# A change to a kernel

A Trainium2 kernel in raw Bass. Each change is traced through the code before it is run; then its result is given, and at the end why.

## The inputs

From the reference program:

~~~python
D_MODEL = 1024
BATCH = 1
SEQ = 2048
DEPTH = 1
DEC_BATCH = 8
DEC_SEQ = 4
PAST_LEN = 16384
PAGE_SIZE = 128
MIX_W = D_MODEL
H_GLA = 4
DV_GLA = MIX_W // 2 // H_GLA
DK_GLA = DV_GLA // 2
GLA_RANK = 16
GLA_TAU = 16.0
H_GDN = 4
DK_GDN = MIX_W // 2 // H_GDN
DV_GDN = DK_GDN
GDN_CONV_W = 4
D_FF = ((8 * D_MODEL // 3) + 127) // 128 * 128
FFN_CONV_W = 3
CHUNK = 32
EPS = 1e-6
GLA_QK = H_GLA * DK_GLA
GLA_V = H_GLA * DV_GLA
GDN_QK = H_GDN * DK_GDN
GDN_V = H_GDN * DV_GDN
GDN_CONV_C = 2 * GDN_QK + GDN_V
IN_SIZES = [GLA_QK, GLA_QK, GLA_V, GLA_V, GLA_RANK, GDN_CONV_C, GDN_V, H_GDN, H_GDN]
N_IN = sum(IN_SIZES)
IN_IDX = list(np.cumsum(IN_SIZES)[:-1].tolist())
kernel_name = "hymba_gla_gdn_convffn_step"
_drawn_inputs = setup_inputs
def setup_inputs(seed: int = 0) -> dict:
    key = jax.random.key(seed)
    ks = jax.random.split(key, 24)
    nrm = jax.random.normal
    f32 = jnp.float32
    dt_min, dt_max = 0.001, 0.1
    dt0 = jnp.exp(jax.random.uniform(ks[13], (DEPTH, H_GDN), f32) * (np.log(dt_max) - np.log(dt_min)) + np.log(dt_min))
    return {
        "x_prompt": nrm(ks[0], (BATCH, SEQ, D_MODEL), f32),
        "x_sample": nrm(ks[1], (DEC_BATCH, DEC_SEQ, D_MODEL), f32),
        "state_gla": 0.3 * nrm(ks[2], (DEPTH, DEC_BATCH, H_GLA, DK_GLA, DV_GLA), f32),
        "state_gdn": 0.1 * nrm(ks[3], (DEPTH, DEC_BATCH, H_GDN, DK_GDN, DV_GDN), f32),
        "state_gdn_conv": nrm(ks[4], (DEPTH, DEC_BATCH, GDN_CONV_W - 1, GDN_CONV_C), f32),
        "state_ffn_conv": nrm(ks[5], (DEPTH, DEC_BATCH, FFN_CONV_W - 1, 2 * D_FF), f32),
        "norm1_g": 1.0 + 0.02 * nrm(ks[6], (DEPTH, D_MODEL), f32),
        "w_in": nrm(ks[7], (DEPTH, D_MODEL, N_IN), f32) * D_MODEL ** -0.5,
        "gla_w_a2": nrm(ks[8], (DEPTH, GLA_RANK, GLA_QK), f32) * GLA_RANK ** -0.5,
        "gla_b_a": 0.1 * nrm(ks[9], (DEPTH, GLA_QK), f32),
        "gla_norm_g": 1.0 + 0.02 * nrm(ks[10], (DEPTH, DV_GLA), f32),
        "gdn_conv_w": nrm(ks[11], (DEPTH, GDN_CONV_W, GDN_CONV_C), f32) * GDN_CONV_W ** -0.5,
        "gdn_a_log": jnp.log(jax.random.uniform(ks[12], (DEPTH, H_GDN), f32, 1.0, 16.0)),
        "gdn_dt_bias": dt0 + jnp.log(-jnp.expm1(-dt0)),
        "gdn_norm_g": 1.0 + 0.02 * nrm(ks[14], (DEPTH, DV_GDN), f32),
        "w_out": nrm(ks[15], (DEPTH, MIX_W, D_MODEL), f32) * MIX_W ** -0.5,
        "norm2_g": 1.0 + 0.02 * nrm(ks[16], (DEPTH, D_MODEL), f32),
        "w_up": nrm(ks[17], (DEPTH, D_MODEL, 2 * D_FF), f32) * D_MODEL ** -0.5,
        "ffn_conv_w": nrm(ks[18], (DEPTH, FFN_CONV_W, 2 * D_FF), f32) * FFN_CONV_W ** -0.5,
        "w_down": nrm(ks[19], (DEPTH, D_FF, D_MODEL), f32) * D_FF ** -0.5,
        "norm_f_g": 1.0 + 0.02 * nrm(ks[20], (D_MODEL,), f32),
    }
def setup_inputs(seed=0):
    import zlib
    import numpy as np
    out = dict(_drawn_inputs(seed))
    spreads = {}
    factors = {'gla_norm_g': 6.229, 'gdn_norm_g': 7.196, 'norm2_g': 2.864, 'norm_f_g': 2.95}
    for name, (base, spread) in spreads.items():
        noise = np.random.default_rng([zlib.crc32(name.encode()), seed]).standard_normal(out[name].shape)
        drawn = base * np.exp(spread * noise) if base else spread * noise
        out[name] = __import__('jax').numpy.asarray(drawn.astype(out[name].dtype))
    for name, factor in factors.items():
        out[name] = (out[name] * factor).astype(out[name].dtype)
    return out
~~~

## The kernel

This version passes the check below. Parts that the changes do not touch are left out, as marked.

~~~python
import math
from contextlib import ExitStack
from functools import partial
from itertools import product as every
import concourse.bass as bass
from concourse import mybir
F32 = mybir.dt.float32
I32 = mybir.dt.int32
ALU = mybir.AluOpType
ACT = mybir.ActivationFunctionType
AX_X = mybir.AxisListType.X
D = 1024
T = 2048
NB, TS = 8, 4
S = NB * TS
C = 128
TILES = T // C
KT = D // C
H = 4
DKA, DV = 64, 128
RANK = 16
QKV = 3 * H * DV
CT = QKV // C
# ... lines 24 to 26 left out
GW = NIN // GROUPS
O_QA, O_VA, O_GA, O_LOW, O_QKV, O_Z, O_BETA, O_DEC = 0, 512, 1024, 1536, 1552, 3088, 3600, 3604
# ... lines 29 to 31 left out
NL = len(SPANS)
SAMPLE_LEVELS = [NL - 2, NL - 1]
E_LAST, E_ZERO = NL, NL + 1
LN_AND_EXP = "natural_log_exp_and_others"
NE = NL + 2
ROUND = 3
# ... lines 38 to 41 left out
UW = T // 4 + S // 2
YT = TILES + 1
A_MQ_GLA, A_MV_GLA, A_TAPS, A_WU, A_X = 9216, 10240, 10752, 11588, 14080
# ... lines 45 to 50 stand in the diff
    cwt = arena[:, A_TAPS:A_TAPS + 2 * FT * 19].rearrange("p (c r) -> p c r", r=19)
    return xb, wu, cwt
def sample_states(arena):
    return [arena[:, at:at + n * NB * DV].rearrange("p (h b v) -> p h b v", h=n, b=NB) for at, n in ((0, 2), (4096, H))]
def mixers(nc, arena, s_states_out, x_prompt, x_sample, x_t, state_gla, state_gdn, state_conv, norm1_g, w_in, w_a2, b_a,
           gla_g, conv_w, a_log, dt_bias, gdn_g, w_out, norm2_g, resid, hn_t,
           gla_p, gdn_p, conv_p, conv_s, w_up, ffn_taps):
    with ExitStack() as ctx:
        def sb(name, shape, dt=F32):
            return ctx.enter_context(nc.sbuf_tensor(name, shape, dt))
        bank = [ctx.enter_context(nc.psum_tensor(f"mixer_bank{i}", [C, 512], F32)) for i in range(8)]
        w = arena[:, :].rearrange("p (k n) -> p k n", k=KT)
        ident = sb("ident", [C, C])
# ... lines 64 to 68 left out
        cols_s = sb("cols_s", [C, NB, S])
# ... lines 70 to 76 left out
        alog = sb("alog", [C, H])
        dtb = sb("dtb", [C, H])
        expa = sb("expa", [C, H])
# ... lines 80 to 85 left out
        yn = xr
        hs = yo[:, :].rearrange("p (k i) -> p k i", k=KT)
# ... lines 88 to 100 left out
        ex = sb("ex", [C, NE, 2, C])
# ... lines 102 to 104 left out
        q0 = sb("q0", [C, 2, C])
# ... lines 106 to 111 left out
        tbeta, dabs, dexp, dln, drel, gg, gcol, gend, nbeta, hbeta, egcol, begcol, gdist, gdec = (
# ... lines 113 to 116 left out
        cv = sb("cv", [C, CT, C])
        th = sb("th", [C, CT, C])
        th_s = xc[:, :, :].rearrange("p k i -> p (k i)")[:, 0:CT * S].rearrange("p (c i) -> p c i", c=CT)
        egrow = sb("egrow", [C, H, C])
# ... lines 121 to 137 left out
        taps = [v.rearrange("p h v -> p (h v)") for v in (osq[0], osq[1], ug[:, :, :])]
# ... lines 139 to 146 left out
        hs_gla, hs_gdn = sample_states(arena)
        mq_gdn = after_w(8192, H * NB * S, H, NB, S)
        mq_gla = after_w(A_MQ_GLA, H * NB * S, H, NB, S)
        mkf_gdn = after_w(2048, H * NB * S, H, NB, S)
        mk_gdn = arena[:, 2048:3072].rearrange("p (b v) -> p b v", b=NB)
# ... lines 152 to 157 left out
        uu_s = ltm[:, 0, :]
        kh_s = kh[:, 0, :]
# ... lines 160 to 171 left out
        s_consts_loaded = sem("consts_loaded")
# ... lines 173 to 177 left out
        s_expa_made = sem("expa_made")
# ... lines 179 to 185 left out
        s_turned = sem("turned")
# ... lines 187 to 229 left out
        s_egrow_made = sem("egrow_made")
# ... lines 231 to 234 left out
        s_dmin_made = sem("dmin_made")
# ... lines 236 to 239 left out
        s_kh_made = sem("kh_made")
# ... lines 241 to 254 left out
        s_og_done = sem("og_done")
        s_sg_done = sem("sg_done")
        s_sg_new = sem("sg_new")
        s_hk_done = sem("hk_done")
# ... lines 259 to 262 left out
        s_od_done = sem("od_done")
        s_sd_done = sem("sd_done")
        s_sd_scaled = sem("sd_scaled")
        s_sd_new = sem("sd_new")
# ... lines 267 to 281 left out
        s_y_half_turned = sem("y_half_turned")
        s_hs_half = sem("hs_half")
        s_y_turned = sem("y_turned")
        s_hs_made = sem("hs_made")
# ... lines 286 to 288 left out
        s_st_loaded = sem("st_loaded")
        s_masked_qk = sem("masked_qk")
        s_masked_kf = sem("masked_kf")
        s_masked_k = sem("masked_k")
        s_sg_scaled = sem("sg_scaled")
# ... lines 294 to 296 left out
        s_hs_cleared = sem("hs_cleared")
# ... lines 298 to 301 left out
        s_held = sem("held")
        s_sides_cleared = sem("sides_cleared")
        s_mv_made = sem("mv_made")
# ... lines 305 to 311 left out
        def heads(b):
            return bank[b][:, :].rearrange("p (h i) -> p h i", h=H)
        def which(t):
            return t if isinstance(t, int) else None
        def strip(b, h):
            return bank[b][S * h:S * h + S, 0:DV]
# ... lines 318 to 327 left out
        def level_out(a, l, e, N):
            n = N // 2 if l < NL else N
            c0 = 128 * (a % ROUND) if l < NL else 256
# ... lines 331 to 343 left out
        def _(sp):
# ... lines 345 to 437 left out
            for g in range(2):
                for half, part, slot in X_PARTS:
                    c0 = 2 * N0 * g + N0 * part
# ... lines 441 to 456 left out
            sp.wait_ge(s_sg_new, TILES)
            sp.wait_ge(s_sd_new, TILES)
# ... lines 459 to 472 left out
            for i in range(4, 16):
# ... lines 474 to 478 left out
                    sp.wait_ge(s_states_stored, 16 * (H + 1))
# ... lines 480 to 490 stand in the diff
            sp.wait_ge(s_states_stored, 16 * (H + 1))
# ... lines 492 to 495 left out
        def _(gp):
            gp.memset(ident[:, :], 0.0).then_inc(s_ident_made, 1)
# ... lines 498 to 537 left out
            def mixer(t, n, sample, out):
# ... lines 539 to 555 left out
                for a, l in enumerate(inv):
# ... lines 557 to 562 left out
                    if not turned_later:
                        if a >= 2:
                            gp.wait_ge(s_dx_done, base + a - 1)
                            gp.sem_inc(s_held, 1)
# ... lines 567 to 571 left out
            gp.memset(mq_gla[:, :, :, :], 0.0).then_inc(s_hs_cleared, 1)
# ... lines 573 to 580 left out
            difference(b[T2], b[B22], b[T1]).then_inc(s_early_step, 1)
            difference(b[T3], b[B22], b[T3]).then_inc(s_early_step, 1)
# ... lines 583 to 588 stand in the diff
            def project(m, part, N):
                g, quarter = divmod(part, 4)
                if part == 0:
                    pe.wait_ge(s_hn_out, m)
                if quarter == 0:
# ... lines 594 to 601 left out
                    if g == 5 and m >= 3:
                        pe.wait_ge(s_hs_made, m - 2)
# ... lines 604 to 608 left out
            def project_sample(part):
# ... lines 610 to 618 left out
                for g in range(4):
                    c0 = (4 * r + g) * GW
# ... lines 621 to 636 left out
            def project_sample_out(first, last):
                for i in range(first, last):
# ... lines 639 to 645 left out
                    for half in range(2):
                        r = slice(S * (2 * e + half), S * (2 * e + half) + S)
                        x = pe.matmul(bank[0][r, 0:256], mixt[k // H][:, k % H, 0:S],
                                      chunk[:, 256 * half:256 * half + 256], start=(k == 0), stop=(k == KT - 1))
                    x.then_inc(s_wo_used, 1)
            def y_turn(t, N, half):
                if half == 0:
# ... lines 653 to 659 stand in the diff
                if t is not 0:
# ... lines 661 to 668 left out
            def mixer(t, n, sample, fill, turn_y, following):
# ... lines 670 to 673 left out
                pe.wait_ge(s_sd_new, t)
                for p in range(3):
                    if p == 2:
                        pe.wait_ge(s_mix_out, 2 * t)
                    for g in range(4):
                        c0 = O_QKV + (4 * p + g) * C
# ... lines 680 to 704 left out
                half = (len(levels) + 1) // 2
# ... lines 706 to 742 left out
                def gla_out():
# ... lines 744 to 746 left out
                    pe.wait_ge(s_sg_new, t)
# ... lines 748 to 752 left out
                    x.then_inc(s_og_done, 1)
                def sample_gla_out(part):
                    if part == 0:
                        pe.wait_ge(s_ked_out, n)
                        pe.wait_ge(s_gla_loaded, 16 * H)
                        pe.wait_ge(s_masked_qk, 1)
# ... lines 759 to 762 left out
                    if part == 3:
                        pe.wait_ge(s_va_copied, n)
                        pe.wait_ge(s_at_level, (NL + 1) * t + len(levels) + 1)
                        for h in range(H):
# ... lines 767 to 774 stand in the diff
                for h in range(H):
                    x = pe.transpose(heads(3)[0:N, h, :], cv[:, 4 + h, 0:N], ident[:, :])
# ... lines 777 to 781 left out
                for h in range(H):
# ... lines 783 to 789 stand in the diff
                    for h in range(H):
                        x = pe.matmul(heads(2)[:, h, :], cv[:, 4 + h, :], hgdn[:, h, :], start=True, stop=True)
                    x.then_inc(s_hk_done, 1)
# ... lines 793 to 798 left out
                def turn_mixed(g):
                    pe.wait_ge(s_o_gated, 2 * t + g + 1)
                    if not sample and g == 0:
                        pe.wait_ge(s_sg_new, n)
# ... lines 803 to 805 left out
                def block_products(a, l, out, left, right, r, N):
# ... lines 807 to 810 left out
                    for b in range(0, N, width):
                        k = slice(b, b + width)
# ... lines 813 to 818 stand in the diff
                        turn_mixed(0)
# ... lines 820 to 823 left out
                    for h in range(H):
                        if a:
                            x = block_products(a, l, heads(5)[0:N, h], ltm[0:N, h], xi[0:N, h], 0, N)
# ... lines 827 to 832 stand in the diff
                        x.then_inc(s_xi_turned, 1)
                    if a == 1 and not sample:
                        turn_y(0)
# ... lines 836 to 863 left out
                    if a == 1 and not sample:
                        turn_y(1)
                        fill(24, 25)
                    if a or sample:
                        fill(23 + 2 * a, 24 + 2 * a)
# ... lines 869 to 884 stand in the diff
                for h in range(H):
                    x = pe.matmul(strip(2, h) if sample else heads(2)[:, h, :], xit[0:N, h, 0:N], vb[0:N, h, :],
                                  start=True, stop=True)
                x.then_inc(s_u_done, 1)
                fill(37, 38)
# ... lines 890 to 904 stand in the diff
                    turn_mixed(0)
# ... lines 906 to 919 left out
                x.then_inc(s_od_done, 1)
                fill(38, 40)
                if not sample:
# ... lines 923 to 949 stand in the diff
            for part in range(PARTS):
# ... lines 951 to 967 left out
            def fills(t, m, banks_free):
                def fill(i, j):
                    for part in range(i, j):
                        if part < 16 and part % 2 == 0:
                            if t is not None:
                                project_out(t, part // 2, C, banks_free)
                        elif m is not None:
                            (project_sample if m > TILES else partial(project, m, N=C))\
                                (part=part // 2 if part < 16 else part - 8)
                return fill
            def turn_y(t):
                def turn(half):
                    if t < TILES - 1:
                        pe.wait_ge(s_proj_out, GROUPS * (t + 1) + 3 + half)
                        y_turn(t, C, half)
                    elif half == 1:
                        pe.wait_ge(s_proj_out, GROUPS * (t + 1) + 8)
                        y_turn(t, C, 0)
                        y_turn(t, C, 1)
                return turn
# ... lines 988 to 1003 left out
        def _(act):
# ... lines 1005 to 1038 left out
            def mixer(t, n, sample, out, fill, front):
# ... lines 1040 to 1118 left out
                act.activation(tq[:, :, 0:N], cv[:, :, 0:N], ACT.Tanh, scale=0.5).then_inc(s_conv_tanh, 1)
                act.wait_ge(s_dmin_made, n)
                act.activation(dtt[0:N, :, 0:N], dtt[0:N, :, 0:N], ACT.Exp).then_inc(s_dtt_made, 1)
# ... lines 1122 to 1128 left out
                act.copy(ked[0:N, :], bank[6][0:N, 256:512]).then_inc(s_ked_out, 1)
# ... lines 1130 to 1136 left out
                def norm_k():
                    act.wait_ge(s_k_turned, n)
                    act.activation(ksq[0:N, :, :], heads(3)[0:N, :, :], ACT.Square).then_inc(s_k_squared, 1)
                    act.wait_ge(s_k_summed, n)
                    act.activation(kln[0:N, :], kss[0:N, :], ACT.Ln, bias=eps4[0:N, :]).then_inc(s_k_lned, 1)
                    act.wait_ge(s_k_lned, n)
                    act.wait_ge(s_beta_scaled, 2 * t)
                    act.activation(krr[0:N, :], kln[0:N, :], ACT.Exp, scale=-1.0)
# ... lines 1145 to 1152 stand in the diff
                    y_scaled(t, C)
                def inverse_rms(g, front):
                    act.wait_ge(s_o_summed, 2 * t + g + 1)
                    act.activation(o_lnm[0:N, g, :], o_ss[0:N, g, :], ACT.Ln, scale=1.0 / DV,
                                   bias=(eps, epsq)[g][0:N, :])\
                        .then_inc(s_o_lned, 1)
                    if front:
                        front(1)
                    act.wait_ge(s_o_lned, 2 * t + g + 1)
                    act.activation(o_rs[0:N, g, :], o_lnm[0:N, g, :], ACT.Exp, scale=-0.5)\
                        .then_inc(s_o_rsed, 1)
# ... lines 1164 to 1170 left out
                if not sample:
                    act.wait_ge(s_og_done, n)
# ... lines 1173 to 1178 left out
                for g in range(4, GROUPS - 1):
                    fill(g)
                if sample:
# ... lines 1182 to 1194 stand in the diff
                                   scale=gcols[:, g:g + 1])\
                        .then_inc(s_mix_out, 1)
                act.wait_ge(s_u_done, n)
                act.wait_ge(s_od_done, t)
                if sample:
# ... lines 1200 to 1202 left out
                    act.copy(uu_s, bank[2][:, 0:DV]).then_inc(s_us_out, 1)
# ... lines 1204 to 1206 left out
                act.wait_ge(s_od_done, n)
# ... lines 1208 to 1212 left out
                    act.wait_ge(s_masked_k, 1)
# ... lines 1214 to 1224 stand in the diff
            front_norm(2, C, range(3))
            def fills(n, m):
                def fill(g):
                    if g == 0:
                        act.wait_ge(s_turned, 5 * n)
                    if g == 1:
                        act.wait_ge(s_va_copied, n)
                    if g == 2:
                        act.wait_ge(s_gates_silu, 2 * n)
                    if g == 7:
                        act.wait_ge(s_d_rel, n)
                        act.wait_ge(s_gates_tanh, 3 * n)
                    evacuate(m, g, C)
                return fill
            def last_fill(g):
# ... lines 1240 to 1251 left out
                for i in range(4):
                    r, c0 = slice(S * i, S * i + S), (first + i) * GW
# ... lines 1254 to 1256 left out
            for t in range(1, TILES - 1):
                mixer(t, t + 1, False, True, fills(t + 1, t + 2),
                      lambda step, later=t + 3: front_norm(later, C, (step,)))
# ... lines 1260 to 1266 left out
        def _(dve):
# ... lines 1268 to 1272 left out
            def evacuate_out(t, e, N):
                dve.wait_ge(s_wo_used, 16 * (t - 1) + (16 if which(t) == YT else 8 * (e + 1)))
                if e == 0:
                    dve.wait_ge(s_hs_stored, 16 * t)
                    dve.wait_ge(s_xr_loaded, 16 * t)
                dve.sem_inc(s_held, 1)
                if which(t) == YT:
                    for half in range(2):
                        cols = slice(e * 512 + half * 256, e * 512 + half * 256 + 256)
                        r = S * (2 * e + half)
                        x = dve.tensor_tensor(yo[0:S, cols], bank[0][r:r + S, 0:256], xr[0:S, cols], ALU.add)
                    x.then_inc(s_out_out, 1)
                    return
                cols = slice(e * 512, e * 512 + 512)
                dve.tensor_tensor(yo[0:N, cols], bank[e if which(t) == TILES else 0][0:N, :], xr[0:N, cols], ALU.add)\
                    .then_inc(s_out_out, 1)
# ... lines 1289 to 1296 stand in the diff
                keep_y_half(t, N, 0)
                keep_y_half(t, N, 1)
            def mixer(t, n, sample, out, front):
# ... lines 1300 to 1305 left out
                dve.sem_inc(s_held, 1)
# ... lines 1307 to 1311 left out
                def turn_levels(first, last):
                    for a, l in list(enumerate(levels + [NL]))[first:last]:
                        dve.wait_ge(s_at_done, ROUNDS * t + a // ROUND + 1)
                        dve.wait_ge(s_at_level, (NL + 1) * t + a)
                        dve.sem_inc(s_held, 1)
# ... lines 1317 to 1406 left out
                half = (len(levels) + 1) // 2
# ... lines 1408 to 1440 left out
                dve.wait_ge(s_egrow_made, n)
# ... lines 1442 to 1446 left out
                x.then_inc(s_dmin_made, 1)
# ... lines 1448 to 1456 left out
                if sample:
                    turn_levels(0, len(levels))
                    evacuate_out(t, 0, C)
# ... lines 1460 to 1465 stand in the diff
                    .then_inc(s_lt_made, 1)
                dve.wait_ge(s_k_squared, n)
                dve.wait_ge(s_k_lned, t)
                dve.tensor_reduce(kss[0:N, :], ksq[0:N, :, :], AX_X, ALU.add).then_inc(s_k_summed, 1)
                dve.wait_ge(s_qk_done, n)
                dve.wait_ge(s_dti_made, n)
# ... lines 1472 to 1483 stand in the diff
                        .then_inc(s_kh_made, 1)
# ... lines 1485 to 1491 left out
                dve.tensor_tensor(vb[0:N, :, :], heads(4)[0:N, :, :],
                                  hbeta[0:N, :].unsqueeze(2).to_broadcast([N, H, DV]), ALU.mult)\
                    .then_inc(s_vb_made, 1)
# ... lines 1495 to 1512 stand in the diff
                        r = slice(64 * (h % 2), 64 * (h % 2) + 64)
                        x = dve.scalar_tensor_tensor(out=hgla[r, h, :], in0=hgla[r, h, :],
                                                     scalar=ex[r, E_ZERO, h // 2, C - 1:C],
                                                     in1=heads(7)[r, h, :], op0=ALU.mult, op1=ALU.add)
                    x.then_inc(s_sg_new, 1)
                def subtract_known():
                    dve.wait_ge(s_hk_done, n)
                    dve.wait_ge(s_beg_made, n)
                    dve.wait_ge(s_vb_made, n)
                    for h in range(H):
                        x = dve.scalar_tensor_tensor(out=vb[0:N, h, :],
                                                     in0=strip(2, h) if sample else heads(2)[0:N, h, :],
# ... lines 1525 to 1530 stand in the diff
                def gate_out(g):
# ... lines 1532 to 1541 left out
                for a, l in enumerate(reversed(levels)):
# ... lines 1543 to 1546 left out
                    if a == 0 and not sample:
                        dve.wait_ge(s_kh_made, n)
# ... lines 1549 to 1558 left out
                    if a == 0:
                        dve.wait_ge(s_p_out, NL * t + 1)
# ... lines 1561 to 1567 stand in the diff
                            keep_y_half(t, C, 0)
                    if a == NL - 1:
# ... lines 1570 to 1601 left out
                if sample:
                    dve.wait_ge(s_qg_made, n)
                    for h in range(H):
# ... lines 1605 to 1637 stand in the diff
                                      egrow[:, :, C - 1:C].to_broadcast([C, H, DV]), ALU.mult)\
                        .then_inc(s_sd_scaled, 1)
                dve.wait_ge(s_o_squared, 2 * n)
                dve.tensor_reduce(o_ss[0:N, 1, :], osq[1][0:N, :, :], AX_X, ALU.add).then_inc(s_od_summed, 1)
                dve.wait_ge(s_od_summed, n)
                dve.wait_ge(s_q_summed, n)
                dve.scalar_tensor_tensor(out=o_ss[0:N, 1, :], in0=qss[0:N, :], scalar=EPS * DV * DV,
                                         in1=o_ss[0:N, 1, :], op0=ALU.mult, op1=ALU.add).then_inc(s_o_summed, 1)
                if not sample:
                    dve.wait_ge(s_sd_scaled, n)
                    dve.wait_ge(s_sd_done, n)
                    dve.tensor_tensor(hgdn[:, :, :], hgdn[:, :, :], heads(4), ALU.add)\
                        .then_inc(s_sd_new, 1)
# ... lines 1651 to 1663 stand in the diff
                    add_gdn(1)
            for v, x in ((one, 1.0), (eps, EPS), (eps4, 4 * EPS), (epsq, 4 * EPS * EPS * DV)):
# ... lines 1666 to 1692 left out
def mlp(nc, arena, s_states_out, w_up, w_down, norm_f_g, resid, hn_t, y_p, y_s, ffn_p, ffn_s,
        gla_s, gdn_s):
    with ExitStack() as ctx:
        def sb(name, shape, dt=F32):
            return ctx.enter_context(nc.sbuf_tensor(name, shape, dt))
# ... lines 1698 to 1707 left out
        bank = [ctx.enter_context(nc.psum_tensor(f"mlp_bank{i}", [C, 512], F32)) for i in range(8)]
# ... lines 1709 to 1717 left out
        ident = arena[:, A_WU + 2 * KT * C:A_WU + 2 * KT * C + C]
# ... lines 1719 to 1727 left out
        cv = [sb(f"mcv{e}", [C, UW]) for e in range(2)]
# ... lines 1729 to 1735 left out
        def sem(name):
            return ctx.enter_context(nc.semaphore(name))
# ... lines 1738 to 1815 left out
        def _(sp):
            def x_blocks(ps):
# ... lines 1818 to 1820 left out
                for g in range(G):
                    for half, part, slot in X_PARTS:
                        c0 = t0 + 2 * N * g + N * part
# ... lines 1824 to 1836 left out
            def start(ps):
                if ps:
                    sp.wait_ge(s_y_stored, 16 * 8)
                    sp.wait_ge(s_parts_cleared, 1)
                for b in range(4):
                    rows = slice(ps * T // 2 + b // 2 * 512, ps * T // 2 + b // 2 * 512 + 512)
                    cols = slice(b % 2 * 512, b % 2 * 512 + 512)
                    sp.dma_start(acc[:, 1 + b, :, :], resid[rows, cols].rearrange("(t p) d -> p t d", p=C))\
                        .then_inc(s_acc_loaded, 16)
                if ps:
                    for e in range(2):
                        sp.dma_start(y_parts[64 * e:64 * e + S, :], resid[T:T + S, e * 512:e * 512 + 512])\
                            .then_inc(s_acc_loaded, 16)
# ... lines 1850 to 2021 left out
            def pair(ps, i, p):
                up(ps, 2 * i if isinstance(i, int) else pe.snap(2 * i), 0, lambda: down(ps, i - 1, 1 - p, 0, 0, 2))
                down(ps, i - 1, 1 - p, 0, 2, 14)
                up(ps, 2 * i + 1 if isinstance(i, int) else pe.snap(2 * i + 1), 1,
                   lambda: down(ps, i - 1, 1 - p, 1, 0, 2))
                down(ps, i - 1, 1 - p, 1, 2, 14)
# ... lines 2028 to 2133 left out
        def _(gp):
# ... lines 2135 to 2138 left out
            def x_sums(ps):
                _, G, N, _, _ = PASSES[ps]
                gp.wait_ge(s_act_made, J0[ps])
                for g in range(G):
# ... lines 2143 to 2145 left out
                    step = 3 * g
# ... lines 2147 to 2161 left out
            def weight_sums(ps, f, p):
                gp.wait_ge(s_wu_loaded[p], 16 * (f + p) + 16 * FT * ps)
                if two_before(ps, f) is not 0:
                    gp.wait_ge(s_m3, two_before(ps, f))
                sums(gp, p, s_ws_step, 3 * (FT * ps + f - 1), s_ws_made)
            def taps(ps, f, p):
                if two_before(ps, f) is not 0:
                    gp.wait_ge(s_act_made, two_before(ps, f))
                    gp.wait_ge(s_tails_kept, FT * ps + f - 1)
                F = FT * ps + f
                gp.sem_inc(s_gp_held_mlp, 1)
                gp.tensor_copy(cf[p][:, 0:1, :], cwt[:, bass.ds(f, 1), :])
                gp.tensor_copy(cf[p][:, 1:2, :], cwt[:, bass.ds(f + FT, 1), :]).then_inc(s_cf_made, 1)
                gp.wait_ge(s_cf_made, 2 * F + 1)
                gp.sem_inc(s_gp_held_mlp, 1)
                for e in range(2):
                    if ps:
                        gp.tensor_copy(raw[p][e][:, 0:2].unsqueeze(1), halo[:, e, bass.ds(f, 1), :])
                    x = gp.tensor_copy(raws[p][e][:, :, 0:2], cf[p][:, e, 3:19].rearrange("p (b r) -> p b r", b=NB))
                x.then_inc(s_cf_made, 1)
            def keep(ps, f, p):
# ... lines 2183 to 2205 left out
            def start(ps):
                if ps:
                    gp.wait_ge(s_combined, 21 * ps)
                for m in (1, 6, 7):
                    x = gp.memset(acc[:, m - 1, :, :], 0.0)
                x.then_inc(s_acc_step, 1)
                gp.wait_ge(s_acc_loaded, 64 + 96 * ps)
                gp.wait_ge(s_acc_step, ps + 1)
                for q in range(4):
                    x = gp.tensor_tensor(acc[:, 2, q, :], acc[:, 2, q, :], acc[:, 4, q, :], ALU.subtract)
                x.then_inc(s_acc_ready, 1)
            def step(ps, f, p):
                if not fixed(f, 1):
                    taps(ps, f, p)
                if not fixed(f, FT) or f < FT - 1:
                    weight_sums(ps, f + 1, 1 - p)
                keep(ps, f, p)
            def pair(ps, i):
                f = 2 * i if isinstance(i, int) else gp.snap(2 * i)
                step(ps, f, 0)
                step(ps, f + 1 if isinstance(i, int) else gp.snap(2 * i + 1), 1)
            gp.memset(ident[:, :], 0.0).then_inc(s_ident_made, 1)
# ... lines 2228 to 2233 left out
            gp.tensor_tensor(fold[:, :, :], halves[:, :, 0, :], halves[:, :, 1, :], ALU.add).then_inc(s_fold_made, 1)
            for ps in range(2):
                taps(ps, 0, 0)
                if ps:
                    weight_sums(ps, 0, 0)
                    x_sums(ps)
                else:
# ... lines 2241 to 2248 stand in the diff
        @block.vector
        def _(dve):
            def add(ps, f, p, g, between=(), behind=()):
                N = PASSES[ps][2]
                J = group(ps, f, g)
                c0 = 2 + 2 * N * g
# ... lines 2255 to 2257 left out
                dve.tensor_tensor(v, v, p_bank[:, 0:N], ALU.add).then_inc(s_p_added, 1)
# ... lines 2259 to 2263 left out
                dve.tensor_tensor(v, v, q_bank[:, 0:N], ALU.add).then_inc(s_q1_added, 1)
# ... lines 2265 to 2269 left out
                dve.tensor_tensor(v, v, q_bank[:, 0:N], ALU.add).then_inc(s_q2_added, 1)
            def act_parts(ps, i, p):
                lo, hi = slice(0, 512), slice(512, 1024)
                step = 5 * (10 * ps + i)
                a0, a1 = act_[2 * p], act_[2 * p + 1]
                dve.wait_ge(s_act_made, group(ps, 2 * i + 1, PASSES[ps][1]))
                dve.tensor_tensor(act_sums[:, 0, :], a0[:, hi], a1[:, hi], ALU.add).then_inc(s_sums_step, 1)
                dve.wait_ge(s_sums_step, step + 1)
# ... lines 2278 to 2281 left out
            def weight_parts(ps, i):
                lo, hi = slice(0, 512), slice(512, 1024)
                step = 5 * (10 * ps + i) + 3
# ... lines 2285 to 2296 left out
            def conv(ps, f, p, g, a, i):
                _, G, N, _, _ = PASSES[ps]
                J = group(ps, f, g)
                c0 = 2 * N * g
# ... lines 2301 to 2408 left out
            def pair(ps, i, p):
                act_part, (first, second) = (partial(act_parts, ps, i - 1, 1 - p),), weight_parts(ps, i - 1)
                last = up(ps, i, p, 0, (((), act_part), (first, second)))
                if fixed(i, 2):
                    dve.wait_ge(s_acc_ready, ps + 1)
                down(ps, i - 1, 0)
                last()
                closing = fixed(i, PAIRS) and i == PAIRS - 1
                last = up(ps, i, p, 1, combine_parts(ps) if closing else ())
                down(ps, i - 1, 1)
                last()
# ... lines 2420 to 2435 left out
def hybrid_layer(nc, x_prompt, x_sample, x_t, state_gla, state_gdn, state_gdn_conv,
# ... lines 2437 to 2442 left out
    with nc.sbuf_tensor("arena", [C, KT * NIN], F32) as arena, nc.semaphore("states_out") as s_states_out:
# ... lines 2444 to 2484 left out
~~~

## The check

Each version is built for the chip and then run in the instruction-level simulator with its race detector on. The run must end, and the outputs must be finite and agree with the reference within bounds. A version can fail by a data race, a semaphore race, a deadlock, NaN or inf, wrong values, a read of memory that it has not written, or a refusal by the build. The simulator fills memory that was never written with NaN and refuses most reads of bytes that still belong to an earlier tile.

## Change 1, to the kernel above

~~~diff
--- before.py
+++ after.py
@@ -45,6 +45,8 @@
 B11, B21, B22, T1, T2, T3, T4 = range(7)
 X_PARTS = ((0, 0, B11), (1, 0, B21), (0, 1, T3), (1, 1, B22))
 N0 = 256
+GLA_SUMS = (4, 6, 1, 7)
+GDN_SUMS = ((2, 4, 6, 7), (3, 5, 1, 2))
 def early(arena):
     xb = arena[:, A_X:A_X + 7 * 4 * 528].rearrange("p (b k n) -> p b k n", b=7, k=4)
     wu = arena[:, A_WU:A_WU + 2 * KT * C].rearrange("p (e k c) -> p e k c", e=2, k=KT)
@@ -480,11 +482,11 @@
                 sample_wo(i, wo_s[i - 4], s_wos_loaded)
             out_stores(t, slice((t - 1) * C, t * C), slice((t - 1) * C, t * C), C,
                        lambda: sp.dma_start(xr[0:S, :], x_sample).then_inc(s_xr_loaded, 16))
-            sp.wait_ge(s_sg_new, TILES + H)
             sp.wait_ge(s_out_out, 2 * YT)
             sp.dma_start(resid[T:T + S, :], yo[0:S, :]).then_inc(s_resid_stored, 16)
             sp.wait_ge(s_hs_made, YT)
             sp.dma_start(hn_out[:, :, T:T + S], hs[:, :, 0:S]).then_inc(s_states_out, 16)
+            sp.wait_ge(s_sg_new, TILES + H)
             sp.wait_ge(s_sd_new, TILES + 2 * H)
             sp.wait_ge(s_resid_stored, 16 * YT)
             sp.wait_ge(s_hs_stored, 16 * (TILES + 1))
@@ -583,6 +585,19 @@
             gp.wait_ge(s_early_step, 3)
             difference(b[T4], b[B21], b[T2]).then_inc(s_early_made, 1)
             mixer(TILES, TILES + 1, True, True)
+            gp.wait_ge(s_og_done, TILES + 1)
+            gp.sem_inc(s_held, 1)
+            for g in range(2):
+                eb = ex[:, E_ZERO, g, 0:S].rearrange("p (b i) -> p b i", b=NB)[:, :, TS - 1:TS]
+                x = gp.tensor_tensor(hs_gla[:, g, :, :], hs_gla[:, g, :, :],
+                                     eb.to_broadcast([C, NB, DV]), ALU.mult)
+            x.then_inc(s_sg_scaled, 1)
+            gp.wait_ge(s_od_done, TILES + 1)
+            gp.sem_inc(s_held, 1)
+            for h in range(H):
+                eb = egrow[:, h, 0:S].rearrange("p (b i) -> p b i", b=NB)[:, :, TS - 1:TS]
+                gp.tensor_tensor(hs_gdn[:, h, :, :], hs_gdn[:, h, :, :],
+                                 eb.to_broadcast([C, NB, DV]), ALU.mult).then_inc(s_sd_scaled, 1)
             gp.wait_ge(s_early_x[1], 64)
         @block.tensor
         def _(pe):
@@ -653,7 +668,8 @@
                     pe.wait_ge(s_yn_made, t)
                 for k in range(4):
                     c0 = (4 * half + k) * C
-                    x = pe.transpose(heads(half)[:, k, 0:N], yn[0:N, c0:c0 + C], ident[0:N, 0:N])
+                    out = heads(0)[:, k, 64 * half:64 * half + S] if N == S else heads(half)[:, k, 0:N]
+                    x = pe.transpose(out, yn[0:N, c0:c0 + C], ident[0:N, 0:N])
                 x.then_inc((s_y_half_turned, s_y_turned)[half], 1)
             def turn_heads(t, N):
                 pe.wait_ge(s_proj_out, GROUPS * t + 4)
@@ -767,8 +783,8 @@
                             x = pe.matmul(strip(6, h), at[0:S, h % 2, h // 2, 0:S], va[0:S, h, :],
                                           start=False, stop=True)
                         x.then_inc(s_og_done, 1)
-                fill(*((12, 13) if sample else (20, 21)))
                 if not sample:
+                    fill(20, 21)
                     gla_out()
                 pe.wait_ge(s_q_squared, n)
                 pe.wait_ge(s_at_level, (NL + 1) * t + len(levels) + 1)
@@ -783,7 +799,7 @@
                     x = pe.matmul(heads(7)[0:N, h, 0:N], cv[:, 4 + h, 0:N], cv[:, h, 0:N],
                                   start=True, stop=True)
                 x.then_inc(s_qk_done, 1)
-                fill(*((13, 16) if sample else (21, 22)))
+                fill(*((12, 16) if sample else (21, 22)))
                 if not sample:
                     pe.wait_ge(s_dmin_made, n)
                     pe.wait_ge(s_egrow_made, n)
@@ -813,6 +829,15 @@
                         x = pe.matmul(packed(out[k, b // 2:(b + width) // 2], l), left[:, k], blocks(right[:, k], l, r),
                                       start=True, stop=True)
                     return x
+                def sample_known():
+                    pe.wait_ge(s_egrow_made, n)
+                    pe.wait_ge(s_dmin_made, n)
+                    pe.wait_ge(s_masked_kf, 1)
+                    pe.wait_ge(s_st_loaded, 16 * H)
+                    for b, h in every(range(NB), range(H)):
+                        x = pe.matmul(strip(2, h), mkf_gdn[:, h, b, :], hs_gdn[:, h, b, :],
+                                      start=(b == 0), stop=(b == NB - 1))
+                    x.then_inc(s_hk_done, 1)
                 for a, l in enumerate(reversed(levels)):
                     new = pp[a % 2]
                     if a == 5:
@@ -827,6 +852,8 @@
                         else:
                             x = pe.transpose(heads(5)[0:N, h, 0:N], ltm[0:N, h, 0:N], ident[0:N, 0:N])
                     x.then_inc(s_p_done, 1)
+                    if a == 0 and sample:
+                        sample_known()
                     if a == NL - 1:
                         for h in range(H):
                             x = pe.transpose(heads(4)[0:N, h, 0:N], xi[0:N, h, 0:N], ident[0:N, 0:N])
@@ -869,16 +896,6 @@
                     if sample:
                         sample_gla_out(2 * a + 1)
                 inv_done = NL * t + len(levels)
-                if sample:
-                    pe.wait_ge(s_egrow_made, n)
-                    pe.wait_ge(s_dmin_made, n)
-                    pe.wait_ge(s_masked_kf, 1)
-                    pe.wait_ge(s_st_loaded, 16 * H)
-                    for b, h in every(range(NB), range(H)):
-                        x = pe.matmul(strip(2, h), mkf_gdn[:, h, b, :], hs_gdn[:, h, b, :],
-                                      start=(b == 0), stop=(b == NB - 1))
-                    x.then_inc(s_hk_done, 1)
-                    turn_y()
                 fill(36, 37)
                 pe.wait_ge(s_xit_new, inv_done)
                 pe.wait_ge(s_rhs_made, n)
@@ -890,15 +907,15 @@
                 def add_gla(first, last):
                     for pos in range(first, last):
                         g, q = divmod(pos, 2)
-                        if pos >= 2:
-                            pe.wait_ge(s_sg_new, TILES + pos - 1)
                         for e in range(2):
                             h = 2 * g + e
                             part = (mv_gla[3 + q] if h == 3 else mv_gla[h][:, 4 * q:4 * q + 4, :])
-                            x = pe.matmul(bank[(1, 5, 1, 4)[pos]][64 * e:64 * e + 64, :],
+                            x = pe.matmul(bank[GLA_SUMS[pos]][64 * e:64 * e + 64, :],
                                           ked[0:S, g * C + 64 * e:g * C + 64 * e + 64], part, start=True, stop=True)
                         x.then_inc(s_sg_done, 1)
                 if sample:
+                    turn_y()
+                    pe.wait_ge(s_kh_made, n)
                     pe.wait_ge(s_mq_made, 1)
                     for b, h in every(range(NB), range(H)):
                         pe.matmul(strip(3, h), mq_gdn[:, h, b, :], hs_gdn[:, h, b, :], start=(b == 0), stop=False)
@@ -923,27 +940,27 @@
                     following()
                     turn_mixed(1)
                     return
-                pe.wait_ge(s_mv_made, 1)
-                pe.wait_ge(s_hs_made, TILES)
-                add_gla(0, 2)
                 def add_gdn(q):
                     for b, h in every(range(4), range(H)):
                         r = slice(S * h, S * h + S)
-                        x = pe.matmul(heads((2, 4, 6, 7)[h])[:, b, :], mk_gdn[r, 4 * q + b, :], uu_s[r, :],
+                        x = pe.matmul(heads(GDN_SUMS[q][h])[:, b, :], mk_gdn[r, 4 * q + b, :], uu_s[r, :],
                                       start=True, stop=True)
                     x.then_inc(s_sd_done, 1)
+                pe.wait_ge(s_mv_made, 1)
+                add_gla(0, 1)
+                pe.wait_ge(s_hs_made, TILES)
                 pe.wait_ge(s_mix_out, 2 * t + 1)
                 project_sample_out(0, 8)
-                add_gla(2, 4)
-                pe.wait_ge(s_sg_new, TILES + 2)
                 turn_mixed(1)
+                add_gla(1, 2)
                 pe.wait_ge(s_mix_out, 2 * n)
                 project_sample_out(8, 16)
+                add_gla(2, 4)
                 pe.wait_ge(s_masked_k, 1)
                 pe.wait_ge(s_us_out, 1)
                 pe.wait_ge(s_sg_new, TILES + 4)
                 add_gdn(0)
-                pe.wait_ge(s_sd_new, TILES + H)
+                pe.wait_ge(s_sd_new, TILES + 1)
                 add_gdn(1)
             pe.wait_ge(s_ident_made, 2)
             pe.wait_ge(s_at_cleared, 1)
@@ -1145,8 +1162,8 @@
                     act.activation(krs[0:N, :], kln[0:N, :], ACT.Exp, scale=-0.5).then_inc(s_k_rsed, 1)
                 if sample:
                     act.wait_ge(s_tap, 4 * n)
+                    norm_k()
                     mask_values(((0, 0, 0, NB), (3, 3, 0, 4), (3, 4, 4, 4))).then_inc(s_mv_made, 1)
-                    norm_k()
                     y_square(t, C)
                     y_log(t, C)
                     y_root(t, C)
@@ -1182,13 +1199,13 @@
                     act.wait_ge(s_og_done, n)
                     act.wait_ge(s_mix_turned, 2 * t)
                     square_out(0)
-                    inverse_rms(0, None)
                     act.wait_ge(s_kh_made, n)
                     act.wait_ge(s_rows_copied, 1)
                     act.wait_ge(s_hk_done, n)
                     for b in range(NB):
                         x = act.activation(mk_gdn[:, b, :], kh_s, ACT.Identity, scale=rows_s[:, b:b + 1])
                     x.then_inc(s_masked_k, 1)
+                    inverse_rms(0, None)
                 def keep_mixed(g):
                     act.wait_ge(s_mix_turned, 2 * t + g + 1)
                     act.activation(mixt[g][:, :, 0:N], heads(7 - 2 * g)[:, :, 0:N], ACT.Identity,
@@ -1214,11 +1231,11 @@
                 keep_mixed(1)
             act.wait_ge(s_at_cleared, 1)
             front_norm(1, C, range(3))
-            act.wait_ge(s_consts_loaded, 7 * 16)
-            act.activation(expa[:, :], alog[:, :], ACT.Exp).then_inc(s_expa_made, 1)
             for g in range(GROUPS):
                 evacuate(1, g, C)
                 if g == 1:
+                    act.wait_ge(s_consts_loaded, 7 * 16)
+                    act.activation(expa[:, :], alog[:, :], ACT.Exp).then_inc(s_expa_made, 1)
                     for p in range(3):
                         act.wait_ge(s_cw_turned, p + 1)
                         act.copy(cw[:, 4 * p:4 * p + 4, :], heads(5 + p)[:, :, 0:28]).then_inc(s_cw_out, 1)
@@ -1289,8 +1306,9 @@
             def keep_y_half(t, N, b):
                 if b == 0:
                     dve.wait_ge(s_resid_stored, 16 * t)
-                dve.wait_ge((s_y_half_turned, s_y_turned)[b], t)
-                dve.tensor_tensor(hs[:, 4 * b:4 * b + 4, 0:N], heads(b)[:, :, 0:N],
+                dve.wait_ge(s_y_turned if N == S else (s_y_half_turned, s_y_turned)[b], t)
+                turned = heads(0)[:, :, 64 * b:64 * b + S] if N == S else heads(b)[:, :, 0:N]
+                dve.tensor_tensor(hs[:, 4 * b:4 * b + 4, 0:N], turned,
                                   g2[:, 4 * b:4 * b + 4].unsqueeze(2).to_broadcast([C, 4, N]), ALU.mult)\
                     .then_inc((s_hs_half, s_hs_made)[b], 1)
             def keep_y(t, N):
@@ -1460,6 +1478,17 @@
                 turn_levels(len(levels) if sample else 6, NL + 1)
                 dve.wait_ge(s_q_squared, n)
                 dve.tensor_reduce(qss[0:N, :], qsq[0:N, :, :], AX_X, ALU.add).then_inc(s_q_summed, 1)
+                if sample:
+                    dve.wait_ge(s_hs_cleared, 1)
+                    for h in range(H):
+                        r = slice(64 * (h % 2), 64 * (h % 2) + 64)
+                        x = dve.tensor_tensor(mq_gla[r, h, :, :], cols_s[r, :, :],
+                                              q0[r, h // 2, 0:S].unsqueeze(1).to_broadcast([64, NB, S]), ALU.mult)
+                    x.then_inc(s_masked_qk, 1)
+                    for h in range(H):
+                        x = dve.tensor_tensor(mkf_gdn[:, h, :, :], cols_s[:, :, :],
+                                              cv[:, 4 + h, 0:S].unsqueeze(1).to_broadcast([C, NB, S]), ALU.mult)
+                    x.then_inc(s_masked_kf, 1)
                 dve.wait_ge(s_kk_done, n)
                 dve.wait_ge(s_ltm_made, NL * t)
                 dve.tensor_tensor(lt[0:N, :, 0:N], heads(5)[0:N, :, 0:N], dtt[0:N, :, 0:N], ALU.mult)\
@@ -1472,12 +1501,7 @@
                 dve.tensor_tensor(ab[0:N, :, 0:N], heads(7)[0:N, :, 0:N], dti[0:N, :, 0:N], ALU.mult)\
                     .then_inc(s_ab_made, 1)
                 dve.wait_ge(s_eg_made, n)
-                if sample:
-                    for h in range(H):
-                        x = dve.tensor_scalar(kh_s[S * h:S * h + S, :], heads(3)[0:S, h, :], gdec[0:S, h:h + 1], None,
-                                              ALU.mult)
-                    x.then_inc(s_kh_made, 1)
-                else:
+                if not sample:
                     dve.wait_ge(s_sd_done, t)
                     dve.tensor_tensor(kh[0:N, :, :], heads(3)[0:N, :, :],
                                       gdec[0:N, :].unsqueeze(2).to_broadcast([N, H, DV]), ALU.mult)\
@@ -1495,18 +1519,6 @@
                 dve.wait_ge(s_egrow_made, n)
                 dve.tensor_tensor(cv[:, 0:4, 0:N], cv[:, 0:4, 0:N], egrow[:, :, 0:N], ALU.mult)\
                     .then_inc(s_qg_made, 1)
-                if sample:
-                    dve.wait_ge(s_hs_cleared, 1)
-                    for h in range(H):
-                        r = slice(64 * (h % 2), 64 * (h % 2) + 64)
-                        x = dve.tensor_tensor(mq_gla[r, h, :, :], cols_s[r, :, :],
-                                              q0[r, h // 2, 0:S].unsqueeze(1).to_broadcast([64, NB, S]), ALU.mult)
-                    x.then_inc(s_masked_qk, 1)
-                    for h in range(H):
-                        x = dve.tensor_tensor(mkf_gdn[:, h, :, :], cols_s[:, :, :],
-                                              cv[:, 4 + h, 0:S].unsqueeze(1).to_broadcast([C, NB, S]), ALU.mult)
-                    x.then_inc(s_masked_kf, 1)
-                    evacuate_out(t, 1, C)
                 def keep_gla():
                     dve.wait_ge(s_sg_done, n)
                     for h in range(H):
@@ -1525,6 +1537,11 @@
                                                      scalar=begcol[0:N, h:h + 1], in1=vb[0:N, h, :],
                                                      op0=ALU.mult, op1=ALU.add)
                     x.then_inc(s_rhs_made, 1)
+                def sample_keys():
+                    for h in range(H):
+                        x = dve.tensor_scalar(kh_s[S * h:S * h + S, :], heads(3)[0:S, h, :], gdec[0:S, h:h + 1], None,
+                                              ALU.mult)
+                    x.then_inc(s_kh_made, 1)
                 def sum_squares():
                     dve.wait_ge(s_o_squared, 2 * t + 1)
                     dve.tensor_reduce(o_ss[0:N, 0, :], osq[0][0:N, :, :], AX_X, ALU.add).then_inc(s_o_summed, 1)
@@ -1561,7 +1578,11 @@
                         dve.wait_ge(s_pp_cleared, (NL - 1) * t + 1)
                         dve.tensor_tensor(xi[0:N, :, 0:N], unit, new, ALU.add)\
                             .then_inc(s_xi_new, 1)
-                        if not sample:
+                        if sample:
+                            evacuate_out(t, 1, C)
+                            sample_keys()
+                            subtract_known()
+                        else:
                             keep_gla()
                     if a == 1 and out and not sample:
                         if not last_prompt:
@@ -1605,33 +1626,23 @@
                         x = dve.tensor_tensor(mq_gdn[:, h, :, :], cols_s[:, :, :],
                                               cv[:, h, 0:S].unsqueeze(1).to_broadcast([C, NB, S]), ALU.mult)
                     x.then_inc(s_mq_made, 1)
-                    subtract_known()
                     sum_squares()
                     gate_out(0)
                     keep_y(t, C)
-                    for g in range(2):
-                        eb = ex[:, E_ZERO, g, 0:S].rearrange("p (b i) -> p b i", b=NB)[:, :, TS - 1:TS]
-                        x = dve.tensor_tensor(hs_gla[:, g, :, :], hs_gla[:, g, :, :],
-                                              eb.to_broadcast([C, NB, DV]), ALU.mult)
-                    x.then_inc(s_sg_scaled, 1)
-                    dve.wait_ge(s_sg_scaled, 1)
                 def add_gla(first, last):
                     for pos in range(first, last):
                         g, q = divmod(pos, 2)
+                        dve.wait_ge(s_sg_scaled, 1)
                         dve.wait_ge(s_sg_done, TILES + pos + 1)
                         dve.tensor_tensor(hs_gla[:, g, 4 * q:4 * q + 4, :], hs_gla[:, g, 4 * q:4 * q + 4, :],
-                                          heads((1, 5, 1, 4)[pos]), ALU.add).then_inc(s_sg_new, 1)
-                def scale_gdn(h):
-                    eb = egrow[:, h, 0:S].rearrange("p (b i) -> p b i", b=NB)[:, :, TS - 1:TS]
-                    dve.tensor_tensor(hs_gdn[:, h, :, :], hs_gdn[:, h, :, :],
-                                      eb.to_broadcast([C, NB, DV]), ALU.mult).then_inc(s_sd_scaled, 1)
+                                          heads(GLA_SUMS[pos]), ALU.add).then_inc(s_sg_new, 1)
                 def add_gdn(q):
                     dve.wait_ge(s_sd_done, TILES + q + 1)
                     for h in range(H):
                         dve.tensor_tensor(hs_gdn[:, h, 4 * q:4 * q + 4, :], hs_gdn[:, h, 4 * q:4 * q + 4, :],
-                                          heads((2, 4, 6, 7)[h]), ALU.add).then_inc(s_sd_new, 1)
+                                          heads(GDN_SUMS[q][h]), ALU.add).then_inc(s_sd_new, 1)
                 if sample:
-                    add_gla(0, 2)
+                    add_gla(0, 1)
                 if not sample:
                     dve.wait_ge(s_od_done, n)
                     dve.tensor_tensor(hgdn[:, :, :], hgdn[:, :, :],
@@ -1651,13 +1662,10 @@
                 gate_out(1)
                 front()
                 if sample:
-                    add_gla(2, 4)
-                    dve.wait_ge(s_od_done, n)
-                    for h in range(3):
-                        scale_gdn(h)
+                    add_gla(1, 2)
                     evacuate_out(n, 0, S)
                     evacuate_out(n, 1, S)
-                    scale_gdn(3)
+                    add_gla(2, 4)
                     dve.wait_ge(s_sd_scaled, TILES + H)
                     add_gdn(0)
                     keep_y(n, S)
@@ -2241,8 +2249,15 @@
                     first_x_sums()
                 step(ps, 0, 0)
                 step(ps, 1, 1)
-                start(ps)
-                pair(ps, 1)
+                taps(ps, 2, 0)
+                if ps:
+                    start(ps)
+                    weight_sums(ps, 3, 1)
+                else:
+                    weight_sums(ps, 3, 1)
+                    start(ps)
+                keep(ps, 2, 0)
+                step(ps, 3, 1)
                 for i in range(2, PAIRS - 1):
                     pair(ps, i)
                 pair(ps, PAIRS - 1)
~~~

### Trace

1. Hunks.
- Constants: GLA sum banks 4,6,1,7; GDN banks (2,4,6,7) and (3,5,1,2).
- SP: `s_sg_new >= TILES+H` moves below the `resid` and `hn_out` stores.
- GpSimd: takes over scaling `hs_gla`, `hs_gdn`.
- PE `y_turn`: both sample halves go into bank 0.
- PE fills: sample `fill(12,13)`, `fill(13,16)` merge into `fill(12,16)`.
- PE `sample_known` moves into the level loop at `a == 0`; `turn_y()` moves after the u matmul, followed by a new `s_kh_made` wait.
- PE `add_gla` loses its `s_sg_new` wait; tail reordered; `add_gdn(1)` waits `s_sd_new >= TILES+1`.
- ACT: `norm_k` before `mask_values`; `inverse_rms(0)` after `mk_gdn`; `expa` later.
- DVE: `keep_y_half` follows bank 0; masks earlier; `evacuate_out(t,1)`, `sample_keys`, `subtract_known` move into the loop; scaling removed; tail reordered.
- MLP GpSimd: `pair(ps,1)` unrolled around `start`.

For the sample t=16, n=17, N=S=32, YT=17.

2. Deadlock in the level loop? PE at a=0: `s_p_done`, then `sample_known` waits `s_egrow_made`, `s_dmin_made`, `s_masked_kf`, `s_st_loaded`. DVE makes `s_masked_kf` before its loop, after `s_q_summed`. DVE at a=0: `s_p_out`, `s_xi_new`, then `evacuate_out(16,1)` waits `s_wo_used >= 240+16 = 256`, produced by `fill(12,16)` (parts 12, 14) earlier in PE order. `subtract_known` waits `s_hk_done >= 17`, which PE gives before it needs anything from DVE's a=0 end. `s_vb_made` is earlier on DVE. The chain has no cycle on these lines. The old DVE order evacuated bank 0 before the loop; whether `sample_gla_out` uses bank 0 is in lines left out (its printed target is `strip(6,h)`).

3. Earlier masks. `mkf_gdn` reads `cv[:,4+h]`; DVE has passed `s_q_squared >= 17` and the second `turn_levels`, and PE transposes `cv[:,4+h]` after the same two conditions with no further printed wait. `mkf_gdn` is `after_w(2048,…)`, a region of weight memory; `s_hs_cleared` comes from the memset of `mq_gla`, another region of it, and the wait travels with the block. The `q0` producer is left out.

4. Bank 3. `heads(3)` holds transposed keys, read by `sample_keys`, now later. PE next writes bank 3 with `strip(3,h)`; the new `pe.wait_ge(s_kh_made, n)` stands before it. `turn_y()` writes banks 0 and 1 for tile 16 with N=128. Whether loop matmuls at a=0 touch bank 3 is in left-out lines. ACT waits `s_kh_made >= 17` before `mk_gdn`. `gdec` is covered by `s_eg_made`, earlier on DVE.

5. Bank 2 in `sample_known`. It accumulates four strips in four quadrants, `start=(b == 0)` each; groups in different quadrants are independent per the Trainium skill, "PSUM — Partial Sum Buffer". Between it and `subtract_known`, the loop's printed outputs are banks 5 and 4 and, through `sample_gla_out`, bank 6; lines 836–863 are not printed. The u matmul into `strip(2,h)` waits `s_rhs_made >= 17`, after DVE's read.

6. GpSimd scaling. `hs_gla` is read by the PE output matmuls; `s_og_done >= 17` comes on the last of them, and matmuls complete in program order (the Trainium skill, "TensorE: Matmul & The Clock Gate"). `hs_gdn` readers, `sample_known` and the `mq_gdn` matmuls, precede `s_od_done` 17. `egrow` is ordered through PE's `s_egrow_made` wait. Operands are SBUF only, so GpSimd may take them. DVE waits `s_sg_scaled >= 1` before each add. `s_sd_scaled`: DVE gives 16, GpSimd 4, total 20 = TILES+H. Can GpSimd increments mix with the prompt waits? `s_od_done` 17 follows PE's `s_sd_new >= 16`, which follows DVE's wait `s_sd_scaled >= 16`. Ordered. Only value 20 is waited afterwards, needing all four.

7. GLA sums, waits removed.
- pos 0, bank 4: last read by DVE in `vb` (`heads(4)`) and level work; PE passed `s_rhs_made` and `s_xit_new`. Written after `s_mv_made`.
- pos 1, bank 6: holds `strip(6)` GLA output and `ked` source. `s_mix_out >= 33` follows `turn_mixed(0)`, which follows `s_o_gated` 33, the gated read of that output. `s_ked_out` was waited at part 0.
- pos 2, bank 1: tile 16's second y half, read by `keep_y`; `s_hs_made >= 16` is waited before.
- pos 3, bank 7: mixed group 0 (`heads(7-2g)`), read by `keep_mixed(0)`; `s_mix_out >= 33` covers it.
`turn_mixed(1)` writes bank 5, no longer a GLA sum bank, so the dropped `s_sg_new >= 18` has nothing left to guard there. `project_sample_out(0,8)` writes bank 0 after `s_hs_made` 16.

8. Tail cycle check. PE: `add_gla(0,1)`, project 0–8, `turn_mixed(1)` needs `s_o_gated` 34. DVE: `add_gla(0,1)` needs `s_sg_done` 17 and `s_sg_scaled`, both available; then reduce, `gate_out(1)`. DVE `add_gla(1,2)` needs `s_sg_done` 18, issued after `turn_mixed(1)`. `evacuate_out(17,·)` needs `s_wo_used >= 272`, from project 8–16. `add_gla(2,4)` needs 19, 20. PE waits `s_sg_new >= 20`. Every wait has its producer earlier in the chain. ACT: `mk_gdn` needs `s_kh_made`, `s_hk_done`, both early now; `inverse_rms(0)` needs `s_o_summed` 33 from `sum_squares`, needing only `square_out(0)`.

9. GDN sums. q=0, banks 2,4,6,7: after `s_sg_new >= 20` (4,6,7 drained) and `s_us_out` (bank 2). q=1, banks 3,5,1,2: bank 3 is drained by `gate_out(1)`, before `s_mix_out` 34; bank 5 by `keep_mixed(1)`, `s_mix_out >= 34`; bank 1 by `s_sg_new` 20; bank 2 by DVE's h=0 add, `s_sd_new` 17 = TILES+1. DVE meanwhile reads 4,6,7, disjoint. The sample `y_turn` formerly used bank 1; it now uses bank 0 columns 0:32 and 64:96 of each 128 block, so GDN q=1 in bank 1 has no rival. DVE waits `s_y_turned >= 17` for both halves before reading, so no read overlaps the second write. Bank 0's projection result is read by `evacuate_out` before `s_yn_made` 17.

10. SP. The `resid` store needs `s_out_out >= 34`, `hn_out` needs `s_hs_made >= 17`; neither touches `hs_gla`. The `s_sg_new` wait still precedes the state stores. The `hn_out` DMA increments `s_states_out`, as before.

11. ACT `expa`: consumer waits on `s_expa_made`; `evacuate(1,0..1)` depend on PE projections. `norm_k` waits `s_k_turned`, `s_k_summed`; PE needs `s_mv_made` only in the tail.

12. MLP GpSimd. Old f=2: start, taps, weight_sums(3), keep. New: taps(ps,2,0) first, waiting `s_act_made` of f=0 and `s_tails_kept`, neither needing `s_acc_ready`, which DVE waits in pair 1. For ps=0 `weight_sums(0,3,1)` waits `s_wu_loaded[1] >= 64` and `s_m3` of f=1, from pair 0. Does that weight load depend on `start`? The SP loop is left out; the load reuses slot 1 after f=1. Arguments match `step`'s expansion, and `step(ps,3,1)` equals the second half.

13. Forecast. No printed line shows a fault certain on every schedule. The riskiest new access is `add_gdn(1)` writing bank 2 while DVE drains q=0, closed by `pe.wait_ge(s_sd_new, TILES + 1)`; next is bank 3, closed by `s_kh_made`. The remaining exposure is bank use inside the unprinted level loop and the earlier masks, which would surface as a data race. A pass is expected.

Verdict before the run: it passes the check (chance of passing: 66 in 100).

### Result

The version passed the check. It also gave the right result on a Trainium2 chip.

## Why change 1 passed

A near version failed with a data race:

~~~text
PsumBankConflict: PSUM bank conflict (core 0): DVE READ(mixer_bank0) and the earlier PE WRITE(mixer_bank0) both use PSUM bank 0, partitions 0-31, and nothing orders them: the earlier instruction is PE instruction #8539 and engine DVE is only synchronized with PE instructions through #8535.
Prior Instruction I-11569 :  PE Matmult out=[dt.float32@mixer_bank0_set+448:[[512, 128], [1, 32]]] in=[dt.float32@ident_set:[[128, 32], [1, 32]], dt.float32@xr_set+896:[[1024, 32], [1, 128]]] start_tensor_calc=True stop_tensor_calc=True is_transpose=True tile_size=(32, 128) tile_position=(0, 0)  update:S[y_turned]++1
[cut]
~~~

From that version to this one:

~~~diff
--- before.py
+++ after.py
@@ -1307,5 +1307,5 @@
                 if b == 0:
                     dve.wait_ge(s_resid_stored, 16 * t)
-                dve.wait_ge((s_y_half_turned, s_y_turned)[b], t)
+                dve.wait_ge(s_y_turned if N == S else (s_y_half_turned, s_y_turned)[b], t)
                 turned = heads(0)[:, :, 64 * b:64 * b + S] if N == S else heads(b)[:, :, 0:N]
                 dve.tensor_tensor(hs[:, 4 * b:4 * b + 4, 0:N], turned,
~~~

The weakest place is PSUM bank 0 in the sample `y_turn`. The change sends both halves into one bank: `heads(0)[:, k, 64 * half:64 * half + S]`, columns 0:32 and 64:96 of each 128-column block. Before, half 1 went to bank 1, so DVE could read half 0 after `s_y_half_turned` while PE wrote elsewhere.

The rule comes from the Trainium skill, "PSUM — Partial Sum Buffer": two engines on one bank and quadrant collide even at different addresses, so the guard goes by bank. The line that keeps it right is `dve.wait_ge(s_y_turned if N == S else (s_y_half_turned, s_y_turned)[b], t)`. It holds both reads until the last transpose of half 1 completes.

The near version lacks only this. Its message names I-11569, the transpose carrying `S[y_turned]++1`: output offset 448 = 3·128 + 64, source offset 896 = (4·1 + 3)·128, so half 1, k = 3. DVE was synchronized only through #8535, four instructions before #8539, which fits the last transpose of half 0. The message gives the read only as a DVE read of bank 0; the one line that differs changes only the wait before the read in `keep_y_half` with b = 0 and `N == S`, and that read is of bank 0. The columns are disjoint, yet the bank is shared. The near version on a chip: not run.

The trace in hindsight. Step 9 decided it: it placed both sample halves in bank 0 and closed the overlap with `s_y_turned >= 17`. Step 13 ranked banks 2 and 3 riskier and did not name this one.

One loose phrase, step 2: `fill(12,16)` "(parts 12, 14)" producing `s_wo_used` 256. A fill part calls `project_out(t, part // 2, …)` for even parts, so fill parts 12 and 14 give projection parts 6 and 7; read that way it holds, and the count 16·15 + 16 = 256 is right. Step 2 does name the wrong bank at its end: the evacuation that moved into the loop is `evacuate_out(16, 1, C)`, and `bank[e if which(t) == TILES else 0]` makes it read bank 1, not bank 0. Bank 0 is still evacuated before the loop by `evacuate_out(t, 0, C)`, so the open question belonged to bank 1.

Steps 2, 3, 4, 5 and 12 rested on left-out lines (level-loop banks, `q0`, the MLP weight loads). The pass settles those for this schedule of waits.

To carry over. When a change packs two matmul or transpose outputs that had separate PSUM banks into one bank and quadrant, check that every reader of either part is ordered against the PE writes of both parts (here it waits for the last of them), not just after the write of its own columns.
